# A change to a kernel

A Trainium2 kernel in Tile. Each change is traced through the code before it is run; then its result is given, and at the end why.

## The inputs

From the reference program:

~~~python
D_MODEL = 1024
BATCH = 1
SEQ = 256
DEPTH = 2
N_EVEN = (DEPTH + 1) // 2
N_ODD = DEPTH // 2
HEAD_DIM = 64
ATT_HEADS = D_MODEL // (2 * HEAD_DIM)
ATT_WIDTH = ATT_HEADS * HEAD_DIM
ROPE_DIM = HEAD_DIM // 4
ROPE_THETA = 500000.0
DILATED_BRANCHES = ((128, 1), (512, 4), (2048, 16))
ATT_BLOCK = 128
NEG_INF = -1e30
SSM_WIDTH = D_MODEL - ATT_WIDTH
SSM_GROUP = 16
SSM_GROUPS = SSM_WIDTH // SSM_GROUP
SSM_STATE = 64
EVEN_IN = 3 * ATT_WIDTH + SSM_WIDTH
LRU_WIDTH = D_MODEL
LRU_BLOCKS = 4
LRU_BLOCK_DIM = LRU_WIDTH // LRU_BLOCKS
CONV_WIDTH = 4
RG_C = 8.0
FFN_HIDDEN = -(-8 * D_MODEL // (3 * 256)) * 256
NORM_EPS = 1e-6
GRID_W = 64
ROPE_THETA_2 = 10000.0
Q_BLOCK = 128
EPS = 1e-6
N_MIXERS = 2
N_MEM = 256
MEM_HEADS = 4
MEM_HEAD_DIM = 128
MEM_W = MEM_HEADS * MEM_HEAD_DIM
MLA_HEADS = 8
MLA_Q_RANK = 384
MLA_KV_RANK = 256
MLA_NOPE = 128
MLA_ROPE = 64
MLA_V = 128
MLA_IN_W = MLA_Q_RANK + MLA_KV_RANK + MLA_ROPE
GQA_HEADS = 8
GQA_KV_HEADS = 2
GQA_HEAD_DIM = 128
def setup_inputs(seed=0):
    out = dict(first_inputs(seed))
    for name, value in second_inputs(seed + 1).items():
        if name != "x":
            out[name + "_2"] = value
    return out
def setup_inputs(seed=0):
    import zlib
    import numpy as np
    out = dict(_drawn_inputs(seed))
    spreads = {}
    factors = {'s5_a_re': 8.0,
     'rg_conv_b': 2.902,
     'rg_b_r': 8.0,
     'rg_b_i': 8.0,
     'mem_norm_2': 8.0,
     'norm_mix_2': 6.133,
     'memq_norm_2': 8.0,
     'memk_norm_2': 8.0,
     'mla_q_a_norm_2': 8.0,
     'mla_kv_a_norm_2': 8.0,
     'mla_q_norm_2': 8.0,
     'mla_k_norm_2': 8.0,
     'gqa_q_norm_2': 8.0,
     'gqa_k_norm_2': 8.0}
    for name, (base, spread) in spreads.items():
        noise = np.random.default_rng([zlib.crc32(name.encode()), seed]).standard_normal(out[name].shape)
        drawn = base * np.exp(spread * noise) if base else spread * noise
        out[name] = __import__('jax').numpy.asarray(drawn.astype(out[name].dtype))
    for name, factor in factors.items():
        out[name] = (out[name] * factor).astype(out[name].dtype)
    return out
~~~

## The kernel

This version passes the check below. Parts that the changes do not touch are left out, as marked.

~~~python
import math
from contextlib import ExitStack
import concourse.bass as bass
import concourse.tile as tile
from concourse import mybir
from concourse._compat import with_exitstack
from concourse.masks import make_identity
F32 = mybir.dt.float32
F32R = mybir.dt.float32r
I32 = mybir.dt.int32
AF = mybir.ActivationFunctionType
ALU = mybir.AluOpType
AX = mybir.AxisListType
PSUM = bass.MemoryType.PSUM
P = 128
D = 1024
KD = D // P
FF = 2816
EPS = 1e-6
HALVES = (0, 1)
# ... lines 21 to 81 left out
COLS = {}
def _layout_cols():
    at = 0
# ... lines 85 to 115 left out
class Net:
    def __init__(self, ctx, tc, ins, plan):
        self.tc, self.nc, self.ins, self.plan = tc, tc.nc, ins, plan
# ... lines 119 to 127 left out
        self.const = e(tc.tile_pool(name="const", bufs=1))
# ... lines 129 to 148 left out
    def bank(self):
        return self.mm.tile([P, 512], F32, name=self.name("pm"), tag="pm")
    def tbank(self):
        return self.tr.tile([P, 512], F32, name=self.name("pt"), tag="pt")
    def junkt(self):
        return self.junk.tile([P, 512], F32, name=self.name("j"), tag="j")
    def col(self, name, i=0, n=1):
        at, _ = COLS[name]
# ... lines 157 to 159 left out
    def mul(self, out, a, b):
        return self.tt(out, a, b, ALU.mult)
    def add(self, out, a, b):
# ... lines 163 to 165 left out
    def ts(self, out, a, s1, op0, s2=None, op1=None):
        if op1 is None:
            return self.nc.vector.tensor_scalar(out=out, in0=a, scalar1=s1, scalar2=None, op0=op0)
        return self.nc.vector.tensor_scalar(out=out, in0=a, scalar1=s1, scalar2=s2, op0=op0, op1=op1)
    def stt(self, out, a, s, b, op0, op1):
        return self.nc.vector.scalar_tensor_tensor(out=out, in0=a, scalar=s, in1=b, op0=op0, op1=op1)
    def act(self, out, a, func=AF.Copy, **kw):
        if func == AF.Copy and not isinstance(kw.get("scale", 1.0), float):
            func = AF.Identity
        return self.nc.scalar.activation(out, a, func, **kw)
# ... lines 176 to 184 left out
    def later(self, delay, fn, writes=()):
        self.pending.append((self.pe_time + delay, fn, set(writes)))
# ... lines 187 to 194 left out
    def emit(self, items):
        was, self.running = self.running, True
        for _, fn, _ in items:
# ... lines 198 to 209 left out
    def raw_weights(self, specs):
        out = []
        i = 0
        while i < len(specs):
            group, n = [], 0
            while i < len(specs) and n + specs[i][3] - specs[i][2] <= 1024:
                w = specs[i][3] - specs[i][2]
                group.append((n, w, specs[i]))
# ... lines 218 to 220 left out
            src = self.ins["wall"][self.wall_at : self.wall_at + P * n]
            self.nc.sync.dma_start(out=raw[:, :n], in_=src.rearrange("(p f) -> p f", p=P))
            self.plan.append((self.wall_at, n, [g[2] for g in group]))
            self.wall_at += P * n
            out.append((raw, n, [g[:2] for g in group]))
        return out
    def weights(self, specs):
        out = []
        for raw, n, blocks in self.raw_weights(specs):
            hi = self.wsp.tile([P, 1024], F32R, name=self.name("wh"), tag="wh")
            lo = self.wsp.tile([P, 1024], F32R, name=self.name("wl"), tag="wl")
            self.relief += self.share
            if self.relief >= 1.0:
                self.relief -= 1.0
                self.nc.vector.tensor_copy(hi[:, :n], raw[:, :n])
            else:
                self.act(hi[:, :n], raw[:, :n])
            self.sub(lo[:, :n], raw[:, :n], hi[:, :n].bitcast(F32))
            out += [(hi[:, at : at + w], lo[:, at : at + w]) for at, w in blocks]
        return out
# ... lines 241 to 246 left out
    def group(self, X, h, ws, n, order=None):
        order = list(range(X.K)) if order is None else order
        ps = None
        for k in order:
            self.need((X, h, k))
            if ps is None:
                ps = self.bank()[:, :n]
            self.mm3(ps, X.span(h, k), ws[k], k == order[0], k == order[-1])
        return ps
    def by_weights(self, banks, X, k, ws):
# ... lines 257 to 259 left out
        for f in range(2 * len(banks)):
            o = banks[f // 2][:, (f % 2) * 256 : (f % 2 + 1) * 256]
            w = slice(f * P, (f + 1) * P)
# ... lines 263 to 266 left out
    def wide_t(self, X, mat, c0):
        banks = [self.bank() for _ in (0, 1)]
        for k in range(0, X.K, 4):
            ws = self.weights([(mat, i * P, c0, c0 + 256) for i in range(k, k + 4)])
            for i, (wh, wl) in enumerate(ws, k):
# ... lines 272 to 274 left out
                for f, b in enumerate(banks):
                    w = slice(f * P, (f + 1) * P)
# ... lines 277 to 280 left out
    def wide_sum(self, out, banks):
# ... lines 282 to 284 left out
        for f, b in enumerate(banks):
            self.add(out[:, f * 256 : (f + 1) * 256], b[:, 0:256], c[:, f * 256 : (f + 1) * 256])
    def linear_t(self, X, mat, c0, c1):
        banks = [self.bank() for _ in range((c1 - c0) // 256)]
        for k in range(0, X.K, 2):
            ws = self.weights([(mat, i * P, c0, c1) for i in (k, k + 1)])
            for i in (0, 1):
                self.by_weights(banks, X, k + i, ws[i])
        return banks
# ... lines 294 to 300 stand in the diff
            self.act(out[:, 0:256], ps[:, 0:256])
        self.later(TUNE["rows"], go, [("rows", out.name)])
        return out[:, 0:256], ("rows", out.name)
    def linear32(self, x, mat, c0, c1, sink):
        K = len(x[0])
        ps = [self.bank()[:, : c1 - c0] for h in HALVES]
        k = 0
        for raw, _, blocks in self.raw_weights([(mat, k * P, c0, c1) for k in range(K)]):
            for at, w in blocks:
                for h in HALVES:
                    self.mmul(ps[h], x[h][k], raw[:, at : at + w], k == 0, k == K - 1)
# ... lines 312 to 315 left out
    def linear(self, X, mat, c0, c1, sink, order=None, ahead=(), paired=False):
        order = list(range(X.K)) if order is None else order
        if paired:
            ps = [self.bank()[:, : c1 - c0] for _ in HALVES]
            for i in range(0, X.K, 2):
                ws = ahead[i : i + 2] or self.weights([(mat, k * P, c0, c1) for k in order[i : i + 2]])
# ... lines 322 to 328 left out
        ahead = list(ahead)
        ws = dict(zip(order, ahead + self.weights([(mat, k * P, c0, c1) for k in order[len(ahead) :]])))
        for h in HALVES:
            sink(h, self.group(X, h, ws, c1 - c0, order))
    def rsqrt(self, w, n, out=None):
        z = self.sm(n) if out is None else out
        self.nc.gpsimd.tensor_tensor(out=z, in0=w, in1=self.mhalf[:, 0:n], op=ALU.pow)
        return z
    def sumsq(self, src, width, scale=None):
        parts = []
        scale = math.sqrt(1.0 / width) if scale is None else scale
        for a in src:
            s = self.sm()
            self.act(self.junkt()[:, : a.shape[1]], a, AF.Square, scale=scale, accum_out=s)
            parts.append(s)
        w = self.sm()
        if len(parts) == 1:
            self.ts(w, parts[0], EPS, ALU.add)
        else:
            self.ts(w, parts[0], parts[1], ALU.add, EPS, ALU.add)
        return w
# ... lines 350 to 357 left out
    def transpose4(self, slices):
        pt = self.tbank()
        for i, a in enumerate(slices):
            self.transpose(pt[:, i * P : (i + 1) * P], a)
        return pt
    def parts(self, X, h, k, src, n, gains=None):
# ... lines 364 to 368 left out
        else:
            for i in range(n):
                self.act(hi[:, i], src[:, i], scale=gains[i])
                self.stt(lo[:, i], src[:, i], gains[i], hi[:, i].bitcast(F32), ALU.mult, ALU.subtract)
    def gains(self, name):
        return [self.col(name, i) for i in range(COLS[name][1])]
    def residual(self, X, h, ps, post, gains, last=False, f=None, mean=None):
        x = self.x[h]
        halfs = [x[:, 0:512], x[:, 512:1024]]
        if post is not None:
            w = self.sumsq(ps, D, mean)
            mg = []
            for c in (0, 1):
# ... lines 382 to 384 left out
                else:
                    self.stt(m, ps[c], f, post[c], ALU.mult, ALU.mult)
                mg.append(m)
            r = self.rsqrt(w, 1)
            delay = TUNE["resd"]
            for c in (0, 1):
                self.stt(halfs[c], mg[c], r, halfs[c], ALU.mult, ALU.add)
        else:
            delay = TUNE["resd2"]
            for c in (0, 1):
                if f is None:
                    self.add(halfs[c], ps[c], halfs[c])
                else:
                    self.stt(halfs[c], ps[c], f, halfs[c], ALU.mult, ALU.add)
                if last:
                    self.nc.sync.dma_start(out=self.ins["out"][h, :, c * 512 : (c + 1) * 512], in_=halfs[c])
# ... lines 401 to 403 left out
        return self.rsqrt(self.sumsq(halfs, D), 1)
# ... lines 405 to 411 left out
    def ffn(self, X, r, gate, up, g_at, u_at, down, post, gains, last=False, aside=None):
# ... lines 413 to 422 left out
        rows, key = self.spread_rows(r)
# ... lines 424 to 445 left out
    def rows_out(self, Y, mat, order, tail, gp, gains, last=False, r=(None, None), mean=(None, None)):
        acc = {}
        order = list(order)
        X, R = Operand(self, KD), [None, None]
        def tile(h, k, ws, cs=(0, 1)):
            self.need((Y, h, k))
            if h not in acc:
                acc[h] = [self.bank(), self.bank()]
            for c in cs:
                self.mm3(acc[h][c], Y.span(h, k), ws[c], k == order[0], k == order[-1])
# ... lines 456 to 482 left out
    def attention(self, jobs, Y):
        po = {}
        def finish(i, p3, job, norm):
            if i % 2 == 0:
                po[i] = self.bank()
            bank = po[i - i % 2]
# ... lines 489 to 491 left out
            pt = self.transpose4([p3[:, h, kt * P : (kt + 1) * P] for kt in (0, 1) for h in HALVES])
# ... lines 493 to 535 left out
    def heads_out(self, Y, k, src, scale=1.0):
        hi, lo = Y.both(k, 2)
        src = src.rearrange("p (k f) -> p k f", k=2)
        self.act(hi, src, scale=scale)
        if scale == 1.0:
            self.sub(lo, src, hi.bitcast(F32))
        else:
            self.stt(lo, src, scale, hi.bitcast(F32), ALU.mult, ALU.subtract)
    def head_sumsq(self, src, nh, dh, r=None):
        w = self.sm(nh)
        scale = math.sqrt(1.0 / dh)
        if r is not None:
            scale = self.sm()
            self.ts(scale, r, math.sqrt(1.0 / dh), ALU.mult)
        sq = self.junkt()
        if nh > 4:
            self.act(sq[:, : nh * dh], src, AF.Square, scale=scale)
            self.nc.vector.tensor_reduce(
                out=w, in_=sq[:, : nh * dh].rearrange("p (n d) -> p n d", n=nh), axis=AX.X, op=ALU.add
# ... lines 555 to 557 left out
        self.ts(w, w, EPS, ALU.add)
        return w
    def normed_heads(self, out, src, nh, dh, r, delay, then, writes):
        rs = self.rsqrt(self.head_sumsq(src, nh, dh, r), nh)
        def scaled():
            f = self.sm(nh)
            self.ts(f, rs, r, ALU.mult)
# ... lines 565 to 567 left out
    def memory_kv(self, i, split, X, between):
        R = self.mem_r
# ... lines 570 to 572 left out
        def k_sink(h, ps):
            ke = self.slot()
            def go():
                pt = self.transpose4([ke[:, n * P : (n + 1) * P] for n in range(4)])
                for j in (0, 1):
                    self.act(
                        KT[j].rearrange("p (n t) -> p n t", n=2)[:, :, h * P : (h + 1) * P],
                        pt[:, j * 256 : (j + 1) * 256].rearrange("p (n t) -> p n t", n=2),
                        scale=self.col(f"memk{i}"),
                    )
            self.normed_heads(ke, ps, 4, 128, R[h], TUNE["mkn"], lambda: self.later(TUNE["mkgo"], go, [("mem_kv", i)]), [("mem_kv", i)])
        def v_sink(h, ps):
            self.act(V[h], ps, scale=R[h])
        linear(X, f"w_mem_kv{i}", 0, 512, k_sink)
        if split:
            ahead = self.weights([(f"w_mem_kv{i}", k * P, 512, 1024) for k in range(4)])
            between()
            linear(X, f"w_mem_kv{i}", 512, 1024, v_sink, ahead=ahead)
# ... lines 591 to 594 left out
    def head_factors(self, src, r):
        sc = self.sm(4)
        self.ts(sc, self.rsqrt(self.head_sumsq(src, 4, 128, r), 4), r, ALU.mult, 128.0 ** -0.5, ALU.mult)
        return sc
    def q_mem_sink(self, i, r, state):
        state["q"], state["s"] = [None, None], [None, None]
        def sink(h, ps):
# ... lines 602 to 604 left out
            def go():
                pt = self.transpose4([qe[:, n * P : (n + 1) * P] for n in range(4)])
                qT = self.slot()
                self.act(qT, pt, scale=self.col(f"memq{i}"))
# ... lines 609 to 621 left out
    def axial(self, t, C, S, nh, dh):
        q = dh // 4
        tmp, out = self.slot(), self.slot()
# ... lines 625 to 628 left out
        for b in (0, 1):
            vv = t[:, :n].rearrange("p (m b c) -> p m b c", b=2, c=q)[:, :, 1 - b]
            oo = tmp[:, :n].rearrange("p (m b c) -> p m b c", b=2, c=q)[:, :, b]
# ... lines 632 to 638 left out
        self.add(out[:, :n], out[:, :n], tmp[:, :n])
        return out
    def first_operand(self, src, gain, step=0.0):
        X = Operand(self, KD)
        def go(h, g):
            t = self.slot()
            self.nc.sync.dma_start(out=t, in_=self.ins[src][h, :, g * 512 : (g + 1) * 512])
            self.parts(X, h, 4 * g, t, 4, self.gains(gain)[4 * g : 4 * g + 4])
        for h in HALVES:
            for g in (0, 1):
# ... lines 649 to 654 stand in the diff
        for h in HALVES:
            m = [self.slot() for _ in range(2)]
            X.append([m[k // 4][:, (k % 4) * P : (k % 4 + 1) * P] for k in range(KD)])
            for g in (0, 1):
                self.nc.sync.dma_start(out=m[g], in_=self.ins["memT"][h, :, g * 512 : (g + 1) * 512])
            for k in range(KD):
                self.act(X[h][k], X[h][k], scale=self.col("mem_norm", k))
        return X
    def memory_factors(self):
        for h in HALVES:
            rows = [self.slot() for _ in range(2)]
            for g in (0, 1):
                self.nc.sync.dma_start(out=rows[g], in_=self.ins["mem"][h, :, g * 512 : (g + 1) * 512])
            r = self.const.tile([P, 1], F32, name=f"mem_r{h}")
            self.mem_r.append(self.rsqrt(self.sumsq(rows, D), 1, r))
    def cst(self, n=16):
        return self.s5c.tile([P, n], F32, name=self.name("c"), tag=self.name("ct"))
    def s5_exps(self):
# ... lines 673 to 675 left out
        self.act(dt, self.col("log_dt", 0, 16), AF.Exp)
        self.mul(xr, a_re, dt)
        self.mul(th, a_im, dt)
        self.act(rho, xr, AF.Exp)
        self.act(rho4, xr, AF.Exp, scale=4.0)
        self.s5_base = th, rho, rho4
        self.lru_e = self.const.tile([P, 8], F32, name="lru_e")
        lam = self.col("lam", 0, 8)
        self.stt(self.lru_e, lam, -1.0, lam, ALU.mult, ALU.max)
        self.act(self.lru_e, self.lru_e, AF.Exp, scale=-1.0)
# ... lines 686 to 708 stand in the diff
        nc = self.nc
        cst = self.cst
        a_re, a_im = self.col("a_re", 0, 16), self.col("a_im", 0, 16)
        _, rho, rho4 = self.s5_base
        s1, c1, tmp = self.s5_turn
        def cmul(x, y, out=None):
            r, i = (cst(), cst()) if out is None else out
            self.mul(r, x[0], y[0])
            self.mul(tmp, x[1], y[1])
            self.sub(r, r, tmp)
            self.mul(i, x[0], y[1])
            self.mul(tmp, x[1], y[0])
            self.add(i, i, tmp)
# ... lines 722 to 731 left out
        self.ts(nr, a[0][0], 1.0, ALU.subtract)
        self.mul(den, a_re, a_re)
        self.mul(tmp, a_im, a_im)
        self.add(den, den, tmp)
        nc.vector.reciprocal(den, den)
        self.mul(fr, nr, a_re)
        self.mul(tmp, a[0][1], a_im)
        self.add(fr, fr, tmp)
        self.mul(fr, fr, den)
        self.mul(fi, a[0][1], a_re)
        self.mul(tmp, nr, a_im)
        self.sub(fi, fi, tmp)
        self.mul(fi, fi, den)
        sb, tb = self.s5_bc, self.big()
        self.ts(sb[:, 768:1024], sb[:, 768:1024], -1.0, ALU.mult)
# ... lines 747 to 763 left out
        self.add(bb[1], t1[:, 256:512], t2[:, 0:256])
# ... lines 765 to 773 left out
        def products(um, m, ts):
            w = [t[:, : 32 * m].rearrange("p (i b j) -> p i b j", i=2, b=16) for t in ts]
# ... lines 776 to 779 left out
        def sums(w, m):
            self.sub(self.E[:, :, m : 2 * m], w[0][:, 0], w[1][:, 1])
            self.add(self.F[:, :, m : 2 * m], w[0][:, 1], w[1][:, 0])
        um = [u4]
        def doubling():
            for m in (1, 2, 4, 8, 16):
# ... lines 786 to 791 left out
                yield
                sums(w, m)
                self.sub(rr, rr, ii)
                self.add(ri, ri, ri)
                um.append((rr, ri))
                yield
        steps = doubling()
        step = lambda: next(steps, None)
        down = [t[:, 0:48].rearrange("p (n b) -> p n b", b=16)[:, ::-1] for t in powers]
        for o, (f1, f2), op in ((cw_re, (0, 1), ALU.subtract), (cw_im, (1, 0), ALU.add)):
# ... lines 802 to 808 left out
        self.BA, self.CA = ([self.big(), self.big()] for _ in range(2))
# ... lines 810 to 815 left out
        for o, (x, y), op in ((cw_re, (c_re, c_im), ALU.add), (cw_im, (c_im, c_re), ALU.subtract)):
# ... lines 817 to 822 left out
        for _ in steps:
            pass
        sums(products(um[-1], 32, (t1, t2)), 32)
        for i, c in enumerate((c_re, c_im)):
            pad(C0[i], c, 1)
        def turn(i):
            for g in range(4):
                pt = self.transpose4([self.CA[i][:, n * P : (n + 1) * P] for n in range(4 * g, 4 * g + 4)])
                self.act(self.BA[i][:, g * 512 : (g + 1) * 512], pt)
            pad(self.CA[i], (cw_re, cw_im)[i], 4)
# ... lines 833 to 839 stand in the diff
            k4 = pk.rearrange("p (b r c) -> p b r c", b=4, r=4)
            for b in range(4):
                n = 4 * g + b
                for o, w in ((0, 32), (32, 96)):
                    for i in (0, 1):
                        rhs = C0[i][:, n * 32 : (n + 1) * 32] if o == 0 else self.CA[i][:, n * P : n * P + 96]
                        self.mmul(pk[:32, b * P + o : b * P + o + w], B0[i][:, n * 32 : (n + 1) * 32], rhs, i == 0, i == 1)
            self.add(k4[:32, :, 0], k4[:32, :, 0], dd[:32].rearrange("p (b c) -> p b c", b=16)[:, 4 * g : 4 * g + 4])
# ... lines 848 to 850 left out
    def s5_states(self, U2):
        H = [None, None]
        v = lambda t: t.rearrange("p (b j) -> p b j", b=8)
        def states(g):
            S = [self.bank(), self.bank()]
# ... lines 856 to 863 left out
            self.add(xr, xr, t)
# ... lines 865 to 868 left out
            for x in (xr, xi):
                y = self.slot()
                self.nc.vector.tensor_tensor_scan(out=y, data0=self.decay[g], data1=x, initial=0.0, op0=ALU.mult, op1=ALU.add)
                G.append(v(y)[:, :, 0:63])
# ... lines 873 to 884 left out
            self.add(o, o, t)
            H[g] = hr, hi
        return H, [lambda g=g: states(g) for g in (0, 1)]
    def s5_out(self, U2, H, Y, keys):
        ytm = [self.slot(), self.slot()]
        for g in (0, 1):
            ps = self.bank()
            for b in range(8):
                n = 8 * g + b
                o = ps[:, b * 64 : (b + 1) * 64]
                w, j = slice(n * P, (n + 1) * P), slice(b * 64, (b + 1) * 64)
                self.mmul(o, self.TO[:, w], U2[g][:, j], True, False)
# ... lines 897 to 906 left out
        def turn():
            for h in HALVES:
                pt = self.transpose4([ytm[h][:, k * P : (k + 1) * P] for k in range(4)])
                for g in (0, 1):
                    self.act(
                        yf[g].rearrange("p (k q) -> p k q", k=2)[:, :, h * P : (h + 1) * P],
                        pt[:, g * 256 : (g + 1) * 256].rearrange("p (k q) -> p k q", k=2),
# ... lines 914 to 917 left out
        def glu():
            ws = self.weights([("w_glu", k * P, 0, 512) for k in range(4)])
            for g in (0, 1):
                ps = self.bank()
                for m in (0, 1):
                    o = ps[:, m * 256 : (m + 1) * 256]
                    w = slice((2 * g + m) * P, (2 * g + m + 1) * P)
# ... lines 925 to 931 left out
                self.act(th, ps, AF.Tanh, scale=0.5)
                self.stt(th, th, 1.0, yf[g], ALU.add, ALU.mult)
                self.heads_out(Y, 4 + 2 * g, th, 0.5)
        self.later(TUNE["s5t"], turn, keys)
    def rope(self, h, t):
        v = t.rearrange("p (n d) -> p n d", n=8)
        a, b = v[:, :, 0:8], v[:, :, 8:16]
        cos = self.rcos[:, h * 8 : h * 8 + 8].unsqueeze(1).to_broadcast([P, 8, 8])
        sin = self.rsin[:, h * 8 : h * 8 + 8].unsqueeze(1).to_broadcast([P, 8, 8])
        tmp = self.slot()
        t1, t2, t3, t4 = (tmp[:, i * 64 : (i + 1) * 64].rearrange("p (n d) -> p n d", n=8) for i in range(4))
        self.mul(t1, a, cos)
        self.mul(t2, b, sin)
        self.mul(t3, b, cos)
        self.mul(t4, a, sin)
        self.sub(a, t1, t2)
        self.add(b, t3, t4)
    def first_linear(self, gain, mat, c0, c1, whole, between):
        X, g = Operand(self, KD), self.gains(gain)
        ps = [self.bank()[:, : c1 - c0] for _ in HALVES]
        def load(k, n):
            for h in HALVES:
                cols = slice(k * P, (k + n) * P)
                self.nc.sync.dma_start(out=self.x[h][:, cols], in_=self.ins["x"][h, :, cols])
        def turn(k):
            pt = self.transpose4([self.x[h][:, i * P : (i + 1) * P] for i in (k, k + 1) for h in HALVES])
            return [pt[:, 0:256], pt[:, 256:512]]
        load(0, 2)
        pt = turn(0)
        ws = {}
        for k in range(KD):
            (hi, lo), a = X.both(k), pt[k % 2]
            more = k % 2 == 0 and k + 2 < KD
            coming = {0: (2, 2), 2: (4, 4)}.get(k)
            if k < whole:
                ((raw, _, _),) = self.raw_weights([(mat, k * P, c0, c1)])
# ... lines 968 to 970 left out
                self.ts(b, a, g[k], ALU.mult)
# ... lines 972 to 975 left out
            else:
                if k not in ws:
                    ks = [k] if k < 4 else [k, k + 1]
                    ws = dict(zip(ks, self.weights([(mat, i * P, c0, c1) for i in ks])))
# ... lines 980 to 982 left out
                self.stt(lo, a, g[k], hi.bitcast(F32), ALU.mult, ALU.subtract)
                for h in HALVES:
                    self.mm3(ps[h], X.span(h, k), ws[k], False, k == KD - 1)
            if more:
                ahead = turn(k + 2)
            elif k % 2:
                pt = ahead
            between(k)
        return X, ps
    def even_mixer(self):
# ... lines 993 to 995 left out
        R = []
        ud = self.big()
        U2 = [ud[:, 0:512], ud[:, 512:1024]]
        self.decay = [ud[:, 1024:1536], ud[:, 1536:2048]]
        pos_i = pool.tile([P, 2], I32, name="pos_i")
        pos = pool.tile([P, 2], F32, name="pos")
# ... lines 1002 to 1036 stand in the diff
                for g in (0, 1):
                    turned = nc.vector.transpose(
                        U2[g].rearrange("p (b j) -> p b j", b=8)[:, :, h * 32 : h * 32 + 32], u[:, g * 256 : (g + 1) * 256]
                    )
        qk_big = self.big()
        qT, kT = ([qk_big[:, i * 512 : (i + 1) * 512] for i in ij] for ij in ((0, 1), (2, 3)))
        vz = [self.slot(), self.slot()]
        def qk(h, ps, out):
            t = self.slot()
            self.act(t, ps, scale=R[h])
            self.rope(h, t)
            self.later(TUNE["qk"], lambda: out(self.transpose4([t[:, i * P : (i + 1) * P] for i in range(4)])), ["qk"])
        def q_sink(h, ps):
            qk(h, ps, lambda pt: self.act(qT[h], pt, scale=0.125))
        def k_sink(h, ps):
            def out(pt):
                for g in (0, 1):
                    self.act(
                        kT[g].rearrange("p (i t) -> p i t", i=2)[:, :, h * P : (h + 1) * P],
                        pt[:, g * 256 : (g + 1) * 256].rearrange("p (i t) -> p i t", i=2),
                    )
            qk(h, ps, out)
        def v_sink(h, ps):
            self.act(vz[h], ps, scale=R[h])
        bias = self.const.tile([P, 512], F32, name="dil_bias")
        self.linear(X, "ev_w_in", 512, 1024, k_sink, ahead=ahead, paired=True)
        self.linear(X, "ev_w_in", 0, 512, q_sink)
        self.tc.keep_in_program_order(nc.sync.dma_start(out=bias, in_=self.ins["dil_bias"]))
        whole = self.memory_whole()
# ... lines 1066 to 1071 stand in the diff
            for i, fn in enumerate(fns):
                self.later(TUNE[name] + i * TUNE[name + "d"], fn, ["s5"])
        self.memory_factors()
        def between():
            self.need("qk")
            self.dilated_attention(qT, kT, vz, bias, Y)
# ... lines 1078 to 1082 left out
    def dilated_attention(self, qT, kT, vz, bias, Y):
        nc = self.nc
        def soft(ps, nh, nk, b):
# ... lines 1086 to 1088 left out
            self.add(p3, ps.rearrange("p (n k) -> p n k", n=nh), b.unsqueeze(1).to_broadcast([P, nh, nk]))
            nc.vector.tensor_reduce(out=m, in_=p3, axis=AX.X, op=ALU.max)
            self.ts(m, m, -1.0, ALU.mult)
            for n in range(nh):
                self.act(p3[:, n], p3[:, n], AF.Exp, bias=m[:, n : n + 1], accum_out=l[:, n : n + 1])
            nc.vector.reciprocal(rl, l)
            for n in range(nh):
                self.ts(p3[:, n], p3[:, n], rl[:, n : n + 1], ALU.mult)
            return p3
        def finish(g, e, j, p0, p1, po):
            i = 2 * g + j
            rows = slice(e * 64, e * 64 + 64)
            pt = self.transpose4([p0[:, i], p1[:, j, 0:P], p1[:, j, P:256]])
            pT = self.slot()
            self.act(pT[:, 0:384], pt[:, 0:384])
            o = po[rows, j * 256 : (j + 1) * 256]
            hd = slice((2 * i + e) * 64, (2 * i + e) * 64 + 64)
# ... lines 1106 to 1112 left out
        for e in (0, 1):
            ps = self.bank()
            rows = slice(e * 64, e * 64 + 64)
            for i in range(4):
                self.mmul(
                    ps[:, i * P : (i + 1) * P], qT[0][rows, i * P : (i + 1) * P],
                    kT[i // 2][rows, (i % 2) * 256 : (i % 2) * 256 + P], True, True,
                )
            p0.append(soft(ps, 4, P, bias[:, 0:P]))
        for g in (0, 1):
            po = self.bank()
            for e in (0, 1):
                ps = self.bank()
                rows = slice(e * 64, e * 64 + 64)
                for j in (0, 1):
                    self.mmul(
                        ps[:, j * 256 : (j + 1) * 256], qT[1][rows, (2 * g + j) * P : (2 * g + j + 1) * P],
                        kT[g][rows, j * 256 : (j + 1) * 256], True, True,
                    )
                p1 = soft(ps, 2, 256, bias[:, 256:512])
                for j in (0, 1):
                    self.later(
                        TUNE["dfin"], lambda a=(g, e, j, p0[e], p1, po): finish(*a), [(Y, h, 2 * g + b) for h in HALVES for b in (0, 1)]
                    )
# ... lines 1137 to 1143 stand in the diff
            t = self.slot()
# ... lines 1145 to 1155 stand in the diff
            self.need(("xb", c))
            for k in range(4 * c, 4 * c + 4):
                w = [self.col("conv_w", 8 * i + k) for i in range(4)]
                self.act(xc[:, k], xb[:, k], AF.Identity, scale=w[3], bias=self.col("conv_b", k))
                for lag in (1, 2, 3):
                    self.stt(xc[:, k, lag:], xb[:, k, : 256 - lag], w[3 - lag], xc[:, k, lag:], ALU.mult, ALU.add)
                self.act(v8(XH)[:, k], xc[:, k])
                self.sub(v8(XL)[:, k], xc[:, k], v8(XH)[:, k].bitcast(F32))
        self.linear(X, "od_w_in", 0, 512, x_sink)
        self.later(TUNE["conv"], lambda: conv(0), [("xc", 0)])
        rows, key = self.spread_rows(R)
        banks = self.linear_t(X, "od_w_in", 512, 1024)
# ... lines 1168 to 1180 stand in the diff
        gz = []
        def gate(c):
            for bank in self.linear_t(X, "od_w_in", 1024 + c * 512, 1536 + c * 512):
                z = self.slot()
                self.mul(two(z), two(bank), both)
                gz.append(z)
        ta, ti = v8(self.big()), v8(self.big())
        def gates(b):
            if b < 2:
                self.need(("xc", 0))
            ws = self.weights([("rg", b * 256 + k * P, 0, 512) for k in (0, 1)])
            for q, (dst, bias) in enumerate(((ta, hbr), (ti, hbi))):
                ps = self.bank()
                for m in (0, 1):
                    o = ps[:, m * 256 : (m + 1) * 256]
                    w = slice(q * 256 + m * P, q * 256 + (m + 1) * P)
                    for k in (0, 1):
                        wh, wl = ws[k]
                        xh, xl = v8(XH)[:, 2 * b + k], v8(XL)[:, 2 * b + k]
                        self.mmul(o, wh[:, w], xh, k == 0, False)
                        self.mmul(o, wh[:, w], xl, False, False)
                        self.mmul(o, wl[:, w], xh, False, k == 1)
                    n = 2 * b + m
# ... lines 1204 to 1214 stand in the diff
        self.share = TUNE["lru_share"]
        gates(0)
        gates(1)
        gate(1)
        for z in gz[2:]:
            self.act(z, z, AF.Gelu_apprx_tanh)
        hs, la = v8(self.big()), v8(self.big())
# ... lines 1222 to 1225 left out
        def recur():
            for n in range(0, 8, 2):
                self.act(la[:, n : n + 2], la[:, n : n + 2], AF.Sqrt, scale=0.25)
            for n in range(0, 8, 2):
                s = slice(n, n + 2)
                self.stt(ti[:, s], ti[:, s], 1.0, xc[:, s], ALU.add, ALU.mult)
                self.stt(la[:, s], ta[:, s], 1.0, la[:, s], ALU.add, ALU.mult)
                self.mul(ti[:, s], ti[:, s], la[:, s])
                for k in (n, n + 1):
                    nc.vector.tensor_tensor_scan(out=hs[:, k], data0=ta[:, k], data1=ti[:, k], initial=0.0, op0=ALU.mult, op1=ALU.add)
        self.mem_kv.append(self.memory_kv(1, True, self.mem_x, recur))
# ... lines 1237 to 1246 stand in the diff
        nt = 8 * dim // 512
        pk = [self.slot() for _ in range(nt)]
        for i in range(nt):
            self.nc.sync.dma_start(out=pk[i], in_=self.ins[src][i])
        at = lambda j: pk[j * dim // 512][:, (j * dim) % 512 : (j * dim) % 512 + dim]
        tabs = {}
        for i, who in enumerate(("q", "k")):
            for h in HALVES:
                C, S = (self.rtab.tile([P, dim], F32, name=self.name("rt"), tag=f"rt{who}{h}{j}") for j in range(2))
                self.mul(C, at(2 * h), at(4 + 2 * i))
                self.mul(S, at(2 * h + 1), at(5 + 2 * i))
                tabs[who, h] = (C, S)
        return tabs
    def mla_layer(self, X, R):
# ... lines 1261 to 1266 left out
        def latent(Z, rz, n, gain):
            def f(h, ps):
                z = self.slot()
                self.act(z[:, : n * P], ps[:, : n * P], scale=R[h])
                rz[h] = self.rsqrt(self.sumsq([z[:, : n * P]], n * P), 1)
# ... lines 1272 to 1274 left out
        def kv_sink(h, ps):
            kv_latent(h, ps)
            z = self.slot()
            self.act(z[:, 0:64], ps[:, 256:320], scale=R[h])
            rs = self.rsqrt(self.sumsq([z[:, 0:64]], 64), 1)
            self.ts(z[:, 0:64], z[:, 0:64], rs, ALU.mult)
            t = self.axial(z, *tabs["k", h], 1, 64)
            self.nc.vector.tensor_copy(t[:, 64:128], t[:, 0:64])
            def go():
                pt = self.transpose4([t[:, 0:P]])
                for e in (0, 1):
                    rows = slice(e * 64, e * 64 + 64)
                    self.act(kpT[rows, e * 256 + h * P : e * 256 + (h + 1) * P], pt[rows, 0:P])
# ... lines 1288 to 1291 left out
        self.linear(X, "mla_w_in", 704, 1216, self.q_mem_sink(0, R, mem))
# ... lines 1293 to 1296 left out
        def nope_sink(T, rz, gain, n0, key):
            def sink(h, ps):
                t = self.slot()
                def go():
                    pt = self.transpose4([t[:, i * P : (i + 1) * P] for i in range(4)])
                    self.act(
                        head(T)[:, n0 : n0 + 4, h * P : (h + 1) * P], pt.rearrange("p (n t) -> p n t", n=4), scale=self.col(gain)
# ... lines 1304 to 1339 left out
    def gqa_layer(self, X, R):
# ... lines 1341 to 1345 left out
        def kv_sink(h, ps):
            t = self.slot()
            def turn():
                o = self.axial(t, *tabs["k", h], 2, 128)
                def go():
                    pt = self.transpose4([o[:, i * P : (i + 1) * P] for i in (0, 1)])
                    self.act(head(kT, 2)[:, :, h * P : (h + 1) * P], pt[:, 0:256].rearrange("p (n t) -> p n t", n=2))
                self.later(TUNE["gkgo"], go, ["gk"])
            self.normed_heads(t[:, 0:256], ps[:, 0:256], 2, 128, R[h], TUNE["gkn"], turn, ['gk'])
            self.act(V[:, h * 256 : (h + 1) * 256], ps[:, 256:512], scale=R[h])
        def q_sink(c):
            def sink(h, ps):
                qs[c][h] = self.head_factors(ps, R[h])
                t = self.axial(ps, *tabs["q", h], 4, 128)
                def go():
                    pt = self.transpose4([t[:, i * P : (i + 1) * P] for i in range(4)])
# ... lines 1362 to 1381 left out
    def run(self):
        nc, ins = self.nc, self.ins
        c = self.const
        self.ident = c.tile([P, P], F32, name="ident")
# ... lines 1386 to 1389 left out
        for _ in range(8):
# ... lines 1391 to 1396 left out
        X, R = self.even_mixer()
        self.dump("x_a", X, R)
        X, R = self.ffn(X, R, "gate0", "up0", 0, 0, "down0", 1, "mix_pre1", aside=self.remember)
        self.dump("x_b", X, R)
        X, R = self.odd_mixer(X, R)
        self.dump("x_c", X, R)
        X, R = self.ffn(X, R, "gate1", "up1", 0, 0, "down1", 3, "mix2_0")
        self.dump("x_d", X, R)
        X, R = self.mla_layer(X, R)
        self.dump("x_e", X, R)
        X, R = self.ffn(X, R, "gu2_0", "gu2_0", 0, FF, "down2_0", None, "mix2_1")
        self.dump("x_f", X, R)
        X, R = self.gqa_layer(X, R)
# ... lines 1410 to 1436 left out
def _shape_constants(order):
# ... lines 1438 to 1443 left out
    bias = np.zeros((P, 512), np.float32)
# ... lines 1445 to 1448 left out
    for dim in (64, 128):
# ... lines 1450 to 1453 left out
        cos = np.concatenate([np.cos(ar), np.cos(ar), np.cos(ac), np.cos(ac)], axis=1)
        sin = np.concatenate([-np.sin(ar), np.sin(ar), -np.sin(ac), np.sin(ac)], axis=1)
# ... lines 1456 to 1474 left out
def _arrays(a, plan):
    import numpy as np
    order = _token_order()
    bias, inv, axial = _shape_constants(order)
# ... lines 1479 to 1504 left out
    for at, n, group in plan:
# ... lines 1506 to 1516 left out
    def put(name, v):
        at, n = COLS[name]
# ... lines 1519 to 1535 left out
    for i in range(4):
        at = COLS["conv_w"][0] + 8 * i
# ... lines 1538 to 1543 left out
    rows = np.arange(P)[:, None]
# ... lines 1545 to 1569 left out
    ):
        cos, sin = axial[dim]
        rows = [cos[:P], sin[:P], cos[P:], sin[P:]]
# ... lines 1573 to 1576 left out
~~~

## The check

Each version is built for the chip and then run in the instruction-level simulator with its race detector on. The run must end, and the outputs must be finite and agree with the reference within bounds. A version can fail by a data race, a semaphore race, a deadlock, NaN or inf, wrong values, a read of memory that it has not written, or a refusal by the build. The simulator fills memory that was never written with NaN and refuses most reads of bytes that still belong to an earlier tile. Tile gives a tile its slot at its first write; tiles of one tag take their slots in the order in which the code first writes them, while other ready work may be reordered; a deadlock over slots is found when the kernel is built.

## Change 1, to the kernel above

~~~diff
--- before.py
+++ after.py
@@ -294,7 +294,7 @@
     def spread_rows(self, r):
         out, d = self.slot(), self.slot()
         for h in HALVES:
-            self.ts(d[:, h * P : (h + 1) * P], self.ident, r[h], ALU.mult)
+            self.mark = self.ts(d[:, h * P : (h + 1) * P], self.ident, r[h], ALU.mult)
         def go():
             ps = self.tbank()
             self.mmul(ps[:, 0:256], self.ones, d[:, 0:256], True, True)
@@ -649,6 +649,8 @@
                 self.later((2 * h + g) * step, lambda h=h, g=g: go(h, g), [(X, h, 4 * g + k) for k in range(4)])
         return X
     def remember(self):
+        with self.tc.issue_after(self.mark.ins):
+            self.lru_setup()
         self.mem_x = self.first_operand("memT", "mem_norm", TUNE["mem"])
     def memory_whole(self):
         X = []
@@ -686,23 +688,23 @@
     def lru_setup(self):
         lam = self.col("lam", 0, 8)
         e = self.lru_e
-        m4, hbr, hbi, s, s2 = (self.const.tile([P, 8], F32, name=n) for n in ("m4", "hbr", "hbi", "lru_s", "lru_s2"))
-        self.lru_cols = m4, hbr, hbi
+        m4, m4h, hbr, hbi, s, s2 = (
+            self.const.tile([P, 8], F32, name=n) for n in ("m4", "m4h", "hbr", "hbi", "lru_s", "lru_s2")
+        )
+        self.lru_cols = m4, m4h, hbr, hbi
         self.ts(s, e, 2.0, ALU.add)
         self.nc.vector.reciprocal(s, s)
         self.mul(s, s, e)
         self.mul(s2, s, s)
         self.ts(e, s2, 1.0 / 19.0, ALU.mult, 1.0 / 17.0, ALU.add)
-        yield
         for n in (15, 13, 11, 9, 7, 5, 3, 1):
             self.mul(e, e, s2)
             self.ts(e, e, 1.0 / n, ALU.add)
-            if n in (11, 5):
-                yield
         self.mul(e, e, s)
         self.ts(s, lam, 0.0, ALU.min)
         self.ts(s, s, 4.0, ALU.mult)
         self.stt(m4, e, -8.0, s, ALU.mult, ALU.add)
+        self.ts(m4h, m4, -0.5, ALU.mult)
         self.ts(hbr, self.col("b_r", 0, 8), 0.5, ALU.mult)
         self.ts(hbi, self.col("b_i", 0, 8), 0.5, ALU.mult)
     def s5_setup(self):
@@ -833,7 +835,8 @@
         dd = self.slot()
         nc.sync.dma_start(out=dd[:32], in_=self.ins["s5_d"])
         self.TO = self.big()
-        nc.gpsimd.memset(self.TO, 0.0)
+        for i in range(4):
+            nc.gpsimd.memset(self.TO[:, i * 512 : (i + 1) * 512], 0.0)
         t4 = self.TO.rearrange("p (b r c) -> p b r c", b=16, r=4)
         def inner(g):
             pk = self.bank()
@@ -1002,35 +1005,25 @@
         ang, sin, cos, tmp = (pool.tile([P, 32], F32, name=n) for n in ("ang", "sin", "cos", "sctmp"))
         self.rsin, self.rcos = sin[:, 0:16], cos[:, 0:16]
         self.s5_turn = sin[:, 16:32], cos[:, 16:32], tmp[:, 16:32]
-        sums = []
         def angles():
             nc.vector.tensor_copy(pos, pos_i)
             nc.vector.tensor_copy(ang[:, 16:32], self.s5_base[0])
             for h in HALVES:
                 self.ts(ang[:, h * 8 : h * 8 + 8], self.col("inv_freq", 0, 8), pos[:, h : h + 1], ALU.mult)
             self.reduce_angle(ang, tmp)
+            self.act(sin, ang, AF.Sin)
+            self.act(cos, tmp, AF.Sin)
         def between(k):
             if k == 3:
                 nc.sync.dma_start(out=pos_i, in_=self.ins["pos"])
-            if k in (1, 2, 3):
-                next(lru, None)
-            if k == 5:
-                for i in HALVES:
-                    sums.append(self.sumsq([self.x[i][:, 0:512], self.x[i][:, 512:1024]], D))
-                angles()
-            if k == 6:
-                for _ in lru:
-                    pass
-        lru = self.lru_setup()
         with self.tc.manual_schedule(engines={nc.vector.engine, nc.tensor.engine, nc.scalar.engine}):
             X, ps = self.first_linear("mix_pre0", "ev_w_in", 1536, 2048, 2, between)
-            for w in sums:
-                R.append(self.rsqrt(w, 1))
-            ahead = self.weights([("ev_w_in", k * P, 512, 1024) for k in range(4)])
+            ahead = []
+            for i in HALVES:
+                ahead += self.weights([("ev_w_in", k * P, 512, 1024) for k in (2 * i, 2 * i + 1)])
+                R.append(self.rsqrt(self.sumsq([self.x[i][:, 0:512], self.x[i][:, 512:1024]], D), 1))
             self.s5_bc = self.big()
             self.tc.keep_in_program_order(nc.sync.dma_start(out=self.s5_bc[:, 0:1024], in_=self.ins["s5_bc"]))
-            self.act(sin, ang, AF.Sin)
-            self.act(cos, tmp, AF.Sin)
             for h in HALVES:
                 u = self.slot()
                 evicted = self.act(u, ps[h], scale=R[h])
@@ -1066,6 +1059,7 @@
         self.linear(X, "ev_w_in", 1024, 1536, v_sink)
         Y = Operand(self, KD)
         with self.tc.issue_after(turned.ins), self.tc.issue_after(evicted.ins):
+            angles()
             turns, inner = self.s5_setup()
         H, states = self.s5_states(U2)
         for name, fns in (("s5a", turns), ("s5b", states), ("s5c", inner)):
@@ -1137,7 +1131,7 @@
                 self.poll()
     def odd_mixer(self, X, R):
         nc = self.nc
-        m4, hbr, hbi = self.lru_cols
+        m4, m4h, hbr, hbi = self.lru_cols
         v8 = lambda t: t.rearrange("p (k t) -> p k t", k=8)
         xb, xc = v8(self.big()), v8(self.big())
         def x_sink(h, ps):
@@ -1145,11 +1139,10 @@
             self.act(t, ps, scale=R[h])
             def go():
                 pt = self.transpose4([t[:, i * P : (i + 1) * P] for i in range(4)])
-                for i in range(4):
-                    self.act(
-                        xb[:, i, h * P : (h + 1) * P].rearrange("p (j r) -> p r j", r=4),
-                        pt[:, i * P : (i + 1) * P].rearrange("p (r j) -> p r j", r=4),
-                    )
+                self.act(
+                    xb[:, 0:4, h * P : (h + 1) * P].rearrange("p k (j r) -> p k r j", r=4),
+                    pt.rearrange("p (k r j) -> p k r j", k=4, r=4),
+                )
             self.later(TUNE["xbgo"], go, [("xb", 0)])
         XH, XL = self.big(F32R), self.big(F32R)
         def conv(c):
@@ -1168,13 +1161,11 @@
         self.need(key)
         for i, bank in enumerate(banks):
             for j in (0, 1):
-                for h in HALVES:
-                    at = slice(h * P, (h + 1) * P)
-                    self.mul(
-                        xb[:, 4 + 2 * i + j, at].rearrange("p (j r) -> p r j", r=4),
-                        bank[:, j * 256 + h * P : j * 256 + (h + 1) * P].rearrange("p (r j) -> p r j", r=4),
-                        rows[:, at].rearrange("p (r j) -> p r j", r=4),
-                    )
+                self.mul(
+                    xb[:, 4 + 2 * i + j].rearrange("p (h j r) -> p h r j", h=2, r=4),
+                    bank[:, j * 256 : (j + 1) * 256].rearrange("p (h r j) -> p h r j", h=2, r=4),
+                    rows.rearrange("p (h r j) -> p h r j", h=2, r=4),
+                )
         conv(1)
         two = lambda a: a.rearrange("p (a q) -> p a q", a=2)
         both = rows.unsqueeze(1).to_broadcast([P, 2, 256])
@@ -1204,11 +1195,8 @@
                     self.act(dst[:, n], o, AF.Tanh, scale=0.5, bias=bias[:, n : n + 1])
         def decays(c):
             for n in range(4 * c, 4 * c + 4):
-                self.ts(la[:, n], ta[:, n], 1.0, ALU.add, m4[:, n : n + 1], ALU.mult)
-            for n in range(4 * c, 4 * c + 4):
-                self.act(ta[:, n], la[:, n], AF.Exp)
-            for n in range(4 * c, 4 * c + 4, 2):
-                self.act(la[:, n : n + 2], la[:, n : n + 2], AF.Tanh, scale=-0.5)
+                self.act(la[:, n], ta[:, n], AF.Tanh, scale=m4h[:, n : n + 1], bias=m4h[:, n : n + 1])
+                self.act(ta[:, n], ta[:, n], AF.Exp, scale=m4[:, n : n + 1], bias=m4[:, n : n + 1])
         gate(0)
         for z in gz:
             self.act(z, z, AF.Gelu_apprx_tanh)
@@ -1237,10 +1225,8 @@
         Y = Operand(self, KD)
         self.share = 0.0
         for i, z in enumerate(gz):
-            for j in (0, 1):
-                for h in HALVES:
-                    o = z[:, j * 256 + h * P : j * 256 + (h + 1) * P].rearrange("p (r j) -> p r j", r=4)
-                    self.mul(o, o, hs[:, 2 * i + j, h * P : (h + 1) * P].rearrange("p (j r) -> p r j", r=4))
+            o = z.rearrange("p (m r j) -> p m r j", m=4, r=4)
+            self.mul(o, o, hs[:, 2 * i : 2 * i + 2].rearrange("p k (h j r) -> p (k h) r j", h=2, r=4))
             self.heads_out(Y, 2 * i, z)
         return self.project_out(Y, "od_w_out", 2, "ffn_pre1")
     def rope_tables(self, src, dim, nq):
~~~

### Trace

1. The diff, hunk by hunk.
   - `spread_rows`: keeps the last `ts` instruction in `self.mark`.
   - `remember`: calls `lru_setup` inside `issue_after(self.mark.ins)`.
   - `lru_setup`: no longer a generator. It adds const tile `m4h` [128, 8], and `lru_cols` has four members.
   - `s5_setup`: the memset of `self.TO` (2048 columns) becomes four memsets of 512.
   - `even_mixer`, first hunk: `angles()` now also holds both Sin activations. The call at `k == 5` goes, the lru steps go, and the sums of squares move behind `first_linear`, mixed with two `weights` calls.
   - `even_mixer`, second hunk: `angles()` is called just before `self.s5_setup()`.
   - `odd_mixer`: unpacks four columns. Four activations into `xb` become one, and the two `mul` over h become one.
   - `decays`: six `ts`/`act` forms become two activations per n.
   - Output multiply: four `mul` per z become one.

2. `self.mark`. `ts` returns the instruction, as does the `act` whose `.ins` the code already takes for `evicted`. The loop over `HALVES` leaves the h=1 instruction. Is it set before `remember` runs? `remember` is passed as `aside` to the first `ffn`, which has `rows, key = self.spread_rows(r)`. The line that calls `aside` is left out, so whether it comes before or after that line is not visible. No finding rests on it. `issue_after` only adds ordering edges on the Vector engine from an older instruction to newer ones, and `lru_setup` writes only const tiles, each with a slot of its own, so if `mark` is set no cycle arises from it.

3. `lru_setup`. It reads `self.lru_e`, which is written in `s5_exps` by `stt` and then Exp. It also reads `lam`, `b_r` and `b_i` through `col`. In order: s = 1/(e+2), s = s·e, s2 = s·s, e = s2/19 + 1/17, then eight trips with n = 15 down to 1. The arithmetic is the former one without the yields. `m4` is written by `stt` before `self.ts(m4h, m4, -0.5, ALU.mult)`. The readers are in `odd_mixer`, which `run` calls after the first `ffn`. Written before read if `aside` is called anywhere in that `ffn`. The growth is one [128, 8] tile, 32 bytes of data before padding.

4. The memset of `self.TO`. The slices are 0:512, 512:1024, 1024:1536 and 1536:2048, so together they cover what one memset covered. GpSimd writes SBUF only, which is legal. Later `inner` accesses to `self.TO` overlap these slices and Tile orders them. Closed.

5. `first_linear` region. With `between` reduced to the `pos_i` load, do the sums still see loaded data? `self.x[i][:, 0:512]` and `[:, 512:1024]` are filled by `load`, and the sums now stand after all eight k. `ahead` collects blocks k = 0, 1 from the first `weights` and k = 2, 3 from the second. The former single call asked for the same four blocks at 512 columns each, and `raw_weights` packs two per 1024, so the grouping and the order in `wall` are equal. `R` gets two entries before `self.act(u, ps[h], scale=R[h])`. Closed.

6. `angles()`, the producer of `sin` and `cos`. The lines that write are `self.act(sin, ang, AF.Sin)` and `self.act(cos, tmp, AF.Sin)`. The views are `self.rsin, self.rcos = sin[:, 0:16], cos[:, 0:16]`, and `self.s5_turn` takes columns 16:32. Who reads `rsin` and `rcos`, and when? `rope` does:
   `cos = self.rcos[:, h * 8 : h * 8 + 8]...` followed by `self.mul(t1, a, cos)`.
   `rope` is called in `qk` as `self.rope(h, t)`, outside the lambda that `later` defers.

7. Program order in `even_mixer` after the change:
   - `first_linear`, `ahead`, the u transposes;
   - `self.linear(X, "ev_w_in", 512, 1024, k_sink, ahead=ahead, paired=True)`;
   - `self.linear(X, "ev_w_in", 0, 512, q_sink)`;
   - the `dil_bias` load and the v linear;
   - `Y = Operand(...)`, then `angles()`.

   Could the sinks be deferred past `angles()`? The paired branch's tail is left out, but the q call takes the printed branch `sink(h, self.group(X, h, ws, c1 - c0, order))`, which runs at once. Trip h=0: `q_sink(0, ps)` calls `qk`, which does `self.act(t, ps, scale=R[0])`, then `self.rope(0, t)`, reading `cos[:, 0:8]` and `sin[:, 0:8]`. Trip h=1 reads columns 8:16. Neither tile has any write traced yet.

8. Could another line write them earlier? `sin` and `cos` are fresh tiles from `pool.tile([P, 32], ...)`. The lines between that allocation and the k linear are printed, in the kernel or in the diff. The removed `self.act(sin, ang, AF.Sin)` and `self.act(cos, tmp, AF.Sin)` before the u loop were the writers that preceded `rope`, with `angles()` at k == 5 feeding them. Nothing replaces them there. Could the scheduler pull the later write forward? Dependencies follow traced order: a read traced first and a write traced second is a write-after-read, so the Sin activations must wait for the rope multiplies. The `issue_after(turned.ins)` edges also only push instructions later. The first rope multiply therefore reads bytes that no instruction of this tile wrote. This is a certain fault.

9. The s5 readers of `s5_turn`, columns 16:32, come in `s5_setup`, after `angles()`, so those are in order. Only the rope columns suffer.

10. The `xb` activation. Output `xb[:, 0:4, h*P:(h+1)*P]` as `p k r j` has steps 256, 1, 4 with counts 4, 4, 32. Input `pt` has steps 128, 32, 1. Element (k, r, j) lands at 4j + r in block k, as the four separate activations did. The source is one PSUM bank, 512 fp32. Closed.

11. The rows multiply. `p (h j r) -> p h r j` on `xb` has steps 128, 1, 4. `bank` and `rows` give 128, 32, 1. With h = 1, j = 31, r = 3 the `xb` index is 128 + 127 = 255, the last column. `bank` is the only PSUM input, as the Trainium skill's PSUM page requires of a Vector instruction. Closed.

12. `decays`. Formerly la = (ta + 1)·m4, ta = exp(la), la = tanh(−0.5·la). Now la = tanh(m4h·ta + m4h) with m4h = −0.5·m4, the same value, and it reads `ta` before the next line overwrites it with exp(m4·ta + m4). Scale and bias are per-partition columns, which ScalarE's page allows. Closed.

13. The output multiply. For z, m = 2j + h with step 128. In `hs[:, 2i:2i+2]`, k steps 256 and h steps 128, so `(k h)` merges to step 128, count 4. The last index is 3·128 + 4·31 + 3 = 511 on both sides. Each output element is read only at its own address. Closed.

14. Weighing. The rewritten access patterns and `decays` close. The `aside` position stays unseen and carries no verdict. The one certain fault on every schedule is in steps 7 and 8: `rope` consumes `rcos` and `rsin` before `angles()` produces them. NaN would follow downstream, but the read itself comes first. The forecast is a failure at a read of never-written memory in the first rope multiplies.

Verdict before the run: it reads memory that it has not written, or goes out of bounds (chance of passing: 3 in 100).

### Result

The version read memory that it had not written, or went out of bounds.

~~~text
RuntimeError: Attempt to read data for sbuf tensor cos_128 (id: 23) accessed memory that's uninitialized
~~~

## Trying a fix

Steps 6 to 8 found this fault: cos_128 in the message is the tile `cos`, whose view `self.rcos` feeds `self.mul(t1, a, cos)` before `angles()` writes it. The repair must trace `angles()` before the k linear, whose sinks are the first to call `rope`.

~~~diff
--- before.py
+++ after.py
@@ -1053,4 +1053,6 @@
             self.act(vz[h], ps, scale=R[h])
         bias = self.const.tile([P, 512], F32, name="dil_bias")
+        with self.tc.issue_after(turned.ins), self.tc.issue_after(evicted.ins):
+            angles()
         self.linear(X, "ev_w_in", 512, 1024, k_sink, ahead=ahead, paired=True)
         self.linear(X, "ev_w_in", 0, 512, q_sink)
@@ -1060,5 +1062,4 @@
         Y = Operand(self, KD)
         with self.tc.issue_after(turned.ins), self.tc.issue_after(evicted.ins):
-            angles()
             turns, inner = self.s5_setup()
         H, states = self.s5_states(U2)
~~~

Both Sin activations now precede every `rope` call and `s5_setup` in traced order, so their readers wait for written bytes. The position and angle inputs are ready by then, and the same edges still hold the work behind the u evictions and transposes. No tile is added. The remaining risk is temporaries inside the unprinted `reduce_angle`, or a later fault in the LRU rewrites that the first read hid; steps 10 to 13 speak against the latter. Chance of passing: 88 in 100.

The patched version passed the check.

The pass confirms that tracing `angles()` ahead of the k linear gives `rope` written tables; the patched version was not run on a chip. The patch cures the fault and gives up one part of the change, the position of `angles()` after the v linear. That the k linear's sinks call `rope` first rests on the left-out paired tail of `linear`. The other hunks passed together, so none is proven alone.

## Why change 1 failed

Tile builds dependencies in traced order: a write traced after a read becomes a write after that read and cannot move ahead to feed it. Before the change, `angles()` at `k == 5` and the two Sin lines before the u loop protected these reads.

A chip would be harmed too (not run): the rotation of q and k would use whatever SBUF held, since nothing orders a producer first.

The trace in hindsight. Steps 6 to 8 decided the case, and they hold. One count in step 1 is wrong: "six `ts`/`act` forms become two activations per n". One old `decays(c)` call had three printed calls in three loops and issued 4 `ts`, 4 Exp and 2 Tanh, ten instructions; it now issues eight activations. The unseen paired tail of `linear` does not matter to the verdict, since the q path is printed. Step 2 left open where `aside` is called. The patched version leaves that hunk alone and passes, so `self.mark` is set by then. The pass also agrees with steps 10 to 13 on the access patterns and on `decays`, in the simulator.

To carry over. When a producer is traced later than before, list every reader of each tile it writes, views under other names included, and check that each reader that needs its values is traced after it; a consumer outside a deferred lambda or a generator is traced as soon as its function is called.
